# Multi-block transformer with recurrent, latent and grouped-query attention mixers

A Trainium2 kernel in Tile, and a series of changes to it. Each change is traced through the code, then its result is given.

The kernel builds a chain of mixers and feed-forward blocks over 256 tokens, held as two halves of 128 partitions. Most products with streamed weights are split by `weights` and `parts` into high and low F32R parts and summed by three TensorE matmuls in `mm3`; ScalarE and VectorE evacuate the `pm` and `tr` banks into the `slots` and `bigs` pools. Small pieces of work such as transposes, normalisations and attention jobs are closures in `pending`: `later` gives each a due time on the `pe_time` clock, `poll` emits due ones sorted by time after each `mm3`, and `need` forces out those that write a named key. An attention job runs as `start`, `finish` and `values`, and two neighbouring jobs share one bank that the odd job hands to `heads_out`. The emitted program order decides what each closure reads; the framework then adds the semaphores and the slot waits.

## The inputs

The reference program's inputs, by name, type and shape:

~~~text
x: float32 [1, 256, 1024]
positions: int32 [1, 256]
norm_mix_pre: float32 [2, 1024]
norm_mix_post: float32 [2, 1024]
norm_ffn_pre: float32 [2, 1024]
norm_ffn_post: float32 [2, 1024]
ev_w_in: float32 [1, 1024, 2048]
ev_w_out: float32 [1, 1024, 1024]
s5_a_re: float32 [1, 32, 64]
s5_a_im: float32 [1, 32, 64]
s5_log_dt: float32 [1, 32]
s5_b_re: float32 [1, 32, 64, 16]
s5_b_im: float32 [1, 32, 64, 16]
s5_c_re: float32 [1, 32, 16, 64]
s5_c_im: float32 [1, 32, 16, 64]
s5_d: float32 [1, 32, 16]
s5_w_glu: float32 [1, 512, 512]
od_w_in: float32 [1, 1024, 2048]
od_w_out: float32 [1, 1024, 1024]
rg_conv_w: float32 [1, 4, 1024]
rg_conv_b: float32 [1, 1024]
rg_w_r: float32 [1, 4, 256, 256]
rg_b_r: float32 [1, 1024]
rg_w_i: float32 [1, 4, 256, 256]
rg_b_i: float32 [1, 1024]
rg_lam: float32 [1, 1024]
ffn_w_gate: float32 [2, 1024, 2816]
ffn_w_up: float32 [2, 1024, 2816]
ffn_w_down: float32 [2, 2816, 1024]
mem_2: float32 [1, 256, 1024]
mem_norm_2: float32 [1024]
norm_mix_2: float32 [2, 1024]
norm_ffn_2: float32 [2, 1024]
w_out_2: float32 [2, 1536, 1024]
w_mem_kv_2: float32 [2, 1024, 1024]
memq_norm_2: float32 [2, 128]
memk_norm_2: float32 [2, 128]
w_gate_up_2: float32 [2, 1024, 5632]
w_down_2: float32 [2, 2816, 1024]
mla_w_in_2: float32 [1, 1024, 1216]
mla_q_a_norm_2: float32 [1, 384]
mla_w_q_b_2: float32 [1, 384, 1536]
mla_kv_a_norm_2: float32 [1, 256]
mla_w_kv_b_2: float32 [1, 256, 2048]
mla_q_norm_2: float32 [1, 192]
mla_k_norm_2: float32 [1, 192]
gqa_w_in_2: float32 [1, 1024, 2048]
gqa_q_norm_2: float32 [1, 128]
gqa_k_norm_2: float32 [1, 128]
~~~

## The kernel

This version passes the check below. Parts that the changes do not touch are left out, as marked.

~~~python
import math
from contextlib import ExitStack, contextmanager
import concourse.bass as bass
import concourse.tile as tile
from concourse import mybir
from concourse._compat import with_exitstack
from concourse.masks import make_identity
F32 = mybir.dt.float32
F32R = mybir.dt.float32r
I32 = mybir.dt.int32
AF = mybir.ActivationFunctionType
ALU = mybir.AluOpType
AX = mybir.AxisListType
PSUM = bass.MemoryType.PSUM
P = 128
D = 1024
KD = D // P
FF = 2816
EPS = 1e-6
HALVES = (0, 1)
ROUND = 12582912.0
TWO_PI_1 = 6.28125
TWO_PI_2 = 0.0019350051879882812
TWO_PI_3 = 3.0199159819842835e-07
SIN_MAX = 3.1415925
WALL_SIZE = (
    D * 2048 + 512 * 512 + D * D
    + D * 2048 + 2 * 4 * 256 * 256 + D * D
    + 2 * 3 * D * FF
    + D * 1216 + 384 * 1536 + 256 * 2048 + 1536 * D
    + D * 2048 + 1536 * D
    + 2 * D * D
    + 2 * 3 * D * FF
)
TUNE = {
    "mla_share": 0.5,
    "mla_share2": 0.0,
    "lru_share": 0.35,
    "mj0": 0.0,
    "mj1": 3.5,
    "mh0": 0.0,
    "mh1": 3.0,
    "mi0": 2.0,
    "mi1": 2.5,
    "gj0": 1.5,
    "gj1": 3.0,
    "gh0": 0.5,
    "gh1": 2.0,
    "fin": 4.5,
    "val": 0.8,
    "mkgo": 3.5,
    "mqgo": 1.0,
    "mkn": 2.0,
    "noden": 2.0,
    "nodego": 3.0,
    "ropen": 2.0,
    "ropego": 5.0,
    "kpego": 6.0,
    "gkn": 2.0,
    "gkgo": 4.0,
    "gqgo": 5.5,
    "resd": 1.0,
    "resd2": 1.0,
    "qk": 4.5,
    "dval": 0.8,
    "dfin": 5.5,
    "xbgo": 1.0,
    "conv": 2.0,
    "mem": 8.0,
    "rows": 2.0,
    "s5a": 0.0,
    "s5ad": 2.0,
    "s5b": 4.0,
    "s5bd": 2.0,
    "s5c": 4.0,
    "s5cd": 1.5,
    "tail0": 6,
    "tail1": 6,
    "tail2": 6,
    "tail3": 6,
    "tailf": 5,
    "s5o": 3.0,
    "s5t": 2.5,
    "s5g": 3.0,
    "tfd": 2.0,
}
COLS = {}
def _layout_cols():
    at = 0
    for name, n in (
        ("mix_pre0", 8), ("mix_pre1", 8), ("ffn_pre0", 8), ("ffn_pre1", 8),
        ("mix2_0", 8), ("mix2_1", 8), ("ffn2_0", 8), ("ffn2_1", 8), ("mem_norm", 8),
        ("q_a", 3), ("kv_a", 2), ("q_nope", 1), ("k_nope", 1),
        ("memq0", 1), ("memq1", 1), ("memk0", 1), ("memk1", 1),
        ("a_re", 16), ("a_im", 16), ("log_dt", 16),
        ("conv_w", 32), ("conv_b", 8), ("b_r", 8), ("b_i", 8), ("lam", 8),
        ("inv_freq", 8), ("in_half", 2),
    ):
        COLS[name] = (at, n)
        at += n
    return at
NCOLS = _layout_cols()
class Operand:
    def __init__(self, net, K):
        self.net, self.K = net, K
        self.quads = [None] * ((K + 3) // 4)
    def quad(self, k):
        if self.quads[k // 4] is None:
            self.quads[k // 4] = self.net.big(F32R)
        return self.quads[k // 4].rearrange("p (s k f) -> p s k f", s=2, k=4)
    def span(self, h, k, n=None):
        q, i = self.quad(k), k % 4
        k = i if n is None else slice(i, i + n)
        return [q[..., h * P : (h + 1) * P][:, s, k] for s in (0, 1)]
    def both(self, k, n=1):
        q, i = self.quad(k), k % 4
        return [q[:, s, i : i + n].rearrange("p k f -> p (k f)") for s in (0, 1)]
class Net:
    def __init__(self, ctx, tc, ins, plan):
# ... lines 120 to 129 left out
        self.const = e(tc.tile_pool(name="const", bufs=1))
        self.wraw = e(tc.tile_pool(name="wraw", bufs=4))
        self.wsp = e(tc.tile_pool(name="wsp", bufs=6))
        self.bigs = e(tc.tile_pool(name="bigs", bufs=11))
        self.slots = e(tc.tile_pool(name="slots", bufs=15))
        self.junk = e(tc.tile_pool(name="junk", bufs=1))
        self.small = e(tc.tile_pool(name="small", bufs=48))
        self.s5c = e(tc.tile_pool(name="s5c", bufs=1))
        self.rtab = e(tc.tile_pool(name="rtab", bufs=1))
        self.mm = e(tc.tile_pool(name="mm", bufs=6, space=PSUM))
        self.tr = e(tc.tile_pool(name="tr", bufs=2, space=PSUM))
    def name(self, base):
        self.n += 1
        return f"{base}{self.n}"
    def slot(self, dt=F32):
        return self.slots.tile([P, 512], dt, name=self.name("s"), tag="slot")
    def big(self, dt=F32):
        return self.bigs.tile([P, 2048], dt, name=self.name("b"), tag="big")
    def sm(self, n=1, dt=F32):
        t = self.small.tile([P, 16], dt, name=self.name("m"), tag="sm")
        return t[:, 0:n]
    def bank(self):
        return self.mm.tile([P, 512], F32, name=self.name("pm"), tag="pm")
    def tbank(self):
        return self.tr.tile([P, 512], F32, name=self.name("pt"), tag="pt")
    def junkt(self):
        return self.junk.tile([P, 512], F32, name=self.name("j"), tag="j")
    def col(self, name, i=0, n=1):
        at, _ = COLS[name]
        return self.cpk[:, at + i : at + i + n]
    def tt(self, out, a, b, op):
        return self.nc.vector.tensor_tensor(out=out, in0=a, in1=b, op=op)
    def mul(self, out, a, b):
        return self.tt(out, a, b, ALU.mult)
    def add(self, out, a, b):
        return self.tt(out, a, b, ALU.add)
    def sub(self, out, a, b):
        return self.tt(out, a, b, ALU.subtract)
    def ts(self, out, a, s1, op0, s2=None, op1=None):
        if op1 is None:
            return self.nc.vector.tensor_scalar(out=out, in0=a, scalar1=s1, scalar2=None, op0=op0)
        return self.nc.vector.tensor_scalar(out=out, in0=a, scalar1=s1, scalar2=s2, op0=op0, op1=op1)
    def stt(self, out, a, s, b, op0, op1):
        return self.nc.vector.scalar_tensor_tensor(out=out, in0=a, scalar=s, in1=b, op0=op0, op1=op1)
    def act(self, out, a, func=AF.Copy, **kw):
        if func == AF.Copy and not isinstance(kw.get("scale", 1.0), float):
            func = AF.Identity
        return self.nc.scalar.activation(out, a, func, **kw)
    def mmul(self, out, lhsT, rhs, start, stop):
        self.nc.tensor.matmul(out, lhsT, rhs, start=start, stop=stop)
        n = 1
        for d in rhs.shape[1:]:
            n *= d
        self.pe_time += max(n, 256) / 2400.0 if rhs.dtype == F32R else n / 600.0
    def transpose(self, out, a):
        self.nc.tensor.transpose(out, a, self.ident)
        self.pe_time += 0.107
    def later(self, delay, fn, writes=()):
        self.pending.append((self.pe_time + delay, fn, set(writes)))
    def poll(self, due=None):
        if self.running:
            return
        now = self.pe_time if due is None else due
        ready = [x for x in self.pending if x[0] <= now]
        if ready:
            self.pending = [x for x in self.pending if x[0] > now]
            self.emit(sorted(ready, key=lambda x: x[0]))
    def emit(self, items):
        was, self.running = self.running, True
        for _, fn, _ in items:
            fn()
        self.running = was
    def need(self, *keys):
        keys = set(keys)
        while any(x[2] & keys for x in self.pending):
            last = max(i for i, x in enumerate(self.pending) if x[2] & keys)
            items, self.pending = self.pending[: last + 1], self.pending[last + 1 :]
            self.emit(items)
    def flush(self):
        while self.pending:
            items, self.pending = self.pending, []
            self.emit(items)
    def raw_weights(self, specs):
        out = []
        i = 0
        while i < len(specs):
# ... lines 216 to 221 left out
            raw = self.wraw.tile([P, 1024], F32, name=self.name("wr"), tag="wr")
# ... lines 223 to 228 left out
    def weights(self, specs):
        out = []
        for raw, n, blocks in self.raw_weights(specs):
            hi = self.wsp.tile([P, 1024], F32R, name=self.name("wh"), tag="wh")
            lo = self.wsp.tile([P, 1024], F32R, name=self.name("wl"), tag="wl")
            self.relief += self.share
            if self.relief >= 1.0:
                self.relief -= 1.0
                self.nc.vector.tensor_copy(hi[:, :n], raw[:, :n])
            else:
                self.act(hi[:, :n], raw[:, :n])
            self.sub(lo[:, :n], raw[:, :n], hi[:, :n].bitcast(F32))
            out += [(hi[:, at : at + w], lo[:, at : at + w]) for at, w in blocks]
        return out
    def mm3(self, out, xs, ws, first, last):
        (xh, xl), (wh, wl) = xs, ws
        self.mmul(out, xh, wh, first, False)
        self.mmul(out, xh, wl, False, False)
        self.mmul(out, xl, wh, False, last)
        self.poll()
    def group(self, X, h, ws, n, order=None):
        order = list(range(X.K)) if order is None else order
        ps = None
        for k in order:
            self.need((X, h, k))
            if ps is None:
                ps = self.bank()[:, :n]
            self.mm3(ps, X.span(h, k), ws[k], k == order[0], k == order[-1])
        return ps
# ... lines 258 to 268 left out
    def linear_t(self, X, mat, c0, c1):
        banks = [self.bank() for _ in range((c1 - c0) // 256)]
        for k in range(0, X.K, 2):
            ws = self.weights([(mat, i * P, c0, c1) for i in (k, k + 1)])
            for i in (0, 1):
                self.by_weights(banks, X, k + i, ws[i])
        return banks
# ... lines 276 to 279 left out
        def go():
            ps = self.tbank()
            self.mmul(ps[:, 0:256], self.ones, d[:, 0:256], True, True)
            self.act(out[:, 0:256], ps[:, 0:256])
        self.later(TUNE["rows"], go, [("rows", out.name)])
        return out[:, 0:256], ("rows", out.name)
    def linear32(self, x, mat, c0, c1, sink):
        K = len(x[0])
        ps = [self.bank()[:, : c1 - c0] for h in HALVES]
        k = 0
        for raw, _, blocks in self.raw_weights([(mat, k * P, c0, c1) for k in range(K)]):
# ... lines 291 to 297 left out
    def linear(self, X, mat, c0, c1, sink, order=None, ahead=()):
        order = list(range(X.K)) if order is None else order
        ahead = list(ahead)
        ws = dict(zip(order, ahead + self.weights([(mat, k * P, c0, c1) for k in order[len(ahead) :]])))
        for h in HALVES:
            sink(h, self.group(X, h, ws, c1 - c0, order))
    def rsqrt(self, w, n, out=None):
        z = self.sm(n) if out is None else out
        self.nc.gpsimd.tensor_tensor(out=z, in0=w, in1=self.mhalf[:, 0:n], op=ALU.pow)
        return z
    def sumsq(self, src, width, scale=None):
# ... lines 309 to 314 left out
        if len(parts) == 1:
            self.ts(w, parts[0], EPS, ALU.add)
        else:
            self.ts(w, parts[0], parts[1], ALU.add, EPS, ALU.add)
        return w
    def to_features(self, X, h, k0, slices, gains=None, delay=None):
        for g in range(0, len(slices), 4):
            def go(g=g, part=slices[g : g + 4]):
                ps = self.tbank()
                for i, a in enumerate(part):
                    self.transpose(ps[:, i * P : (i + 1) * P], a)
                self.parts(X, h, k0 + g, ps, len(part), None if gains is None else gains[g : g + 4])
            self.later((TUNE["tfd"] if delay is None else delay) + 0.1 * g, go, [(X, h, k0 + k) for k in range(g, min(g + 4, len(slices)))])
    def transpose4(self, slices):
        pt = self.tbank()
        for i, a in enumerate(slices):
            self.transpose(pt[:, i * P : (i + 1) * P], a)
        return pt
    def parts(self, X, h, k, src, n, gains=None):
        hi, lo = X.span(h, k, n)
        src = src[:, : n * P].rearrange("p (k f) -> p k f", k=n)
        if gains is None:
            self.act(hi, src)
            self.sub(lo, src, hi.bitcast(F32))
        else:
            for i in range(n):
                self.act(hi[:, i], src[:, i], scale=gains[i])
                self.stt(lo[:, i], src[:, i], gains[i], hi[:, i].bitcast(F32), ALU.mult, ALU.subtract)
    def gains(self, name):
        return [self.col(name, i) for i in range(COLS[name][1])]
    def residual(self, X, h, ps, post, gains, last=False):
        x = self.x[h]
        halfs = [x[:, 0:512], x[:, 512:1024]]
        if post is not None:
# ... lines 349 to 356 left out
            for c in (0, 1):
                self.stt(halfs[c], mg[c], r, halfs[c], ALU.mult, ALU.add)
        else:
            delay = TUNE["resd2"]
            for c in (0, 1):
# ... lines 362 to 368 left out
    def load_post(self, i):
        tiles = []
        for c in (0, 1):
            t = self.slot()
            self.nc.sync.dma_start(out=t, in_=self.ins["gpost"][i, :, c * 512 : (c + 1) * 512])
            tiles.append(t)
        return tiles
    def ffn(self, X, r, gate, up, g_at, u_at, down, post, gains, last=False, aside=None):
        nc = self.nc
        HT = Operand(self, FF // P)
        wg = self.weights([(gate, k * P, g_at, g_at + 512) for k in range(KD)])
        wu = self.weights([(up, k * P, u_at, u_at + 512) for k in range(KD)])
        for h in HALVES:
            G, U = self.group(X, h, wg, 512), self.group(X, h, wu, 512)
# ... lines 383 to 389 left out
        for c0 in range(512, FF, 512):
            n = min(512, FF - c0)
            if n == 512:
                G, U = (self.linear_t(X, m, at + c0, at + c0 + n) for m, at in ((gate, g_at), (up, u_at)))
            else:
                G, U = [self.bank()], [self.bank()]
# ... lines 396 to 401 left out
            for i in range(n // 256):
# ... lines 403 to 409 left out
                self.heads_out(HT, c0 // P + 2 * i, t)
        gp = None if post is None else self.load_post(post)
        KF = FF // P
        self.flush()
        return self.rows_out(HT, down, range(KF), TUNE["tailf"], gp, gains, last)
    def rows_out(self, Y, mat, order, tail, gp, gains, last=False):
        acc = {}
        order = list(order)
        X, R = Operand(self, KD), [None, None]
        def tile(h, k, ws):
            self.need((Y, h, k))
            if h not in acc:
                acc[h] = [self.bank(), self.bank()]
            for c in (0, 1):
                self.mm3(acc[h][c], Y.span(h, k), ws[c], k == order[0], k == order[-1])
        def blocks(ks):
            ws = self.weights([(mat, k * P, c * 512, c * 512 + 512) for k in ks for c in (0, 1)])
            return {k: ws[2 * i : 2 * i + 2] for i, k in enumerate(ks)}
        first = order[: len(order) - tail]
        for i in range(0, len(first), 2):
            ws = blocks(first[i : i + 2])
            for k in ws:
                for h in HALVES:
                    tile(h, k, ws[k])
        ws = blocks(order[len(first) :])
        for h in HALVES:
            for k in ws:
                tile(h, k, ws[k])
            R[h] = self.residual(X, h, acc[h], gp, gains, last)
        return X, R
    def project_out(self, Y, mat, post, gains, order=None, tail=4):
        gp = None if post is None else self.load_post(post)
        return self.rows_out(Y, mat, range(Y.K) if order is None else order, tail, gp, gains)
    def sincos(self, ang, sin, cos, tmp):
        self.ts(tmp, ang, 1.0 / (2.0 * math.pi), ALU.mult, ROUND, ALU.add)
        self.ts(tmp, tmp, ROUND, ALU.subtract)
        for c in (TWO_PI_1, TWO_PI_2, TWO_PI_3):
            self.stt(ang, tmp, -c, ang, ALU.mult, ALU.add)
        self.ts(ang, ang, SIN_MAX, ALU.min, -SIN_MAX, ALU.max)
        self.act(sin, ang, AF.Sin)
        self.stt(tmp, ang, -1.0, ang, ALU.mult, ALU.max)
        self.ts(tmp, tmp, -1.0, ALU.mult, 0.5 * math.pi, ALU.add)
        self.act(cos, tmp, AF.Sin)
    def attention(self, jobs, Y):
        po = [None]
        def finish(i, p3, job, norm):
            if i % 2 == 0:
                po[0] = self.bank()
            bank = po[0]
            out = bank[:, (i % 2) * 256 : (i % 2 + 1) * 256]
            if len(self.open) and self.open[0] is norm:
                self.settle()
            pt = self.transpose4([p3[:, h, kt * P : (kt + 1) * P] for kt in (0, 1) for h in HALVES])
            pT = self.slot()
            self.act(pT, pt)
            def values():
                for kt in (0, 1):
                    self.mmul(out, job[2](kt), pT[:, kt * 256 : (kt + 1) * 256], kt == 0, kt == 1)
                if i % 2:
                    self.heads_out(Y, job[3] - 1, bank)
            self.later(TUNE["val"], values, keys(i, job))
        def start(i, job):
            ps = self.bank()
            s3 = ps.rearrange("p (h k) -> p h k", h=2)
            for h in HALVES:
                job[0](s3[:, h], h)
            scale = job[1] if isinstance(job[1], float) else [job[1](h) for h in HALVES]
            m, l, rl = self.sm(2), self.sm(2), self.sm(2)
            self.nc.vector.tensor_reduce(out=m, in_=s3, axis=AX.X, op=ALU.max)
            if isinstance(scale, float):
                self.ts(m, m, -scale, ALU.mult)
            else:
                for h in HALVES:
                    self.stt(m[:, h : h + 1], m[:, h : h + 1], -1.0, scale[h], ALU.mult, ALU.mult)
            self.settle()
            p3 = self.slot().rearrange("p (h k) -> p h k", h=2)
            for h in HALVES:
                self.act(
                    p3[:, h], s3[:, h], AF.Exp, bias=m[:, h : h + 1],
                    scale=scale if isinstance(scale, float) else scale[h], accum_out=l[:, h : h + 1],
                )
            def norm():
                self.nc.vector.reciprocal(rl, l)
                for h in HALVES:
                    self.ts(p3[:, h], p3[:, h], rl[:, h : h + 1], ALU.mult)
            self.open.append(norm)
            self.later(TUNE["fin"], lambda: finish(i, p3, job, norm), keys(i, job))
        def keys(i, job):
            return [(Y, h, job[3] - j) for h in HALVES for j in range(i % 2 + 1)]
        return [(lambda i=i, job=job: start(i, job), keys(i, job)) for i, job in enumerate(jobs)]
    def spread(self, items, delay, step):
        for i, (fn, writes) in enumerate(items):
            self.later(delay + i * step, fn, writes)
    def settle(self):
        while self.open:
            self.open.pop(0)()
    def heads_out(self, Y, k, src, scale=1.0):
        hi, lo = Y.both(k, 2)
        self.act(hi, src, scale=scale)
        if scale == 1.0:
            self.sub(lo, src, hi.bitcast(F32))
        else:
            self.stt(lo, src, scale, hi.bitcast(F32), ALU.mult, ALU.subtract)
    def head_sumsq(self, src, nh, dh, r=None):
# ... lines 514 to 519 left out
        if nh > 4:
# ... lines 521 to 523 left out
            )
        for i in range(nh if nh <= 4 else 0):
            self.act(sq[:, i * dh : (i + 1) * dh], src[:, i * dh : (i + 1) * dh], AF.Square, scale=scale, accum_out=w[:, i : i + 1])
        self.ts(w, w, EPS, ALU.add)
        return w
    def normed_heads(self, out, src, nh, dh, r, delay, then, writes):
        rs = self.rsqrt(self.head_sumsq(src, nh, dh, r), nh)
        def scaled():
            f = self.sm(nh)
            self.ts(f, rs, r, ALU.mult)
            self.mul(*(t.rearrange("p (n d) -> p n d", n=nh) for t in (out, src)), f.unsqueeze(2).to_broadcast([P, nh, dh]))
            then()
        self.later(delay, scaled, writes)
    def memory_kv(self, i, split, X, between):
        R = self.mem_r
        linear = self.linear if split else self.linear32
        kv = self.big()
        KT, V = ([kv[:, n * 512 : (n + 1) * 512] for n in ns] for ns in ((0, 1), (2, 3)))
        def k_sink(h, ps):
            ke = self.slot()
            def go():
                pt = self.transpose4([ke[:, n * P : (n + 1) * P] for n in range(4)])
                for j in (0, 1):
# ... lines 547 to 550 left out
                    )
            self.normed_heads(ke, ps, 4, 128, R[h], TUNE["mkn"], lambda: self.later(TUNE["mkgo"], go, [("mem_kv", i)]), [("mem_kv", i)])
        def v_sink(h, ps):
            self.act(V[h], ps, scale=R[h])
        linear(X, f"w_mem_kv{i}", 0, 512, k_sink)
        if split:
            ahead = self.weights([(f"w_mem_kv{i}", k * P, 512, 1024) for k in range(4)])
            between()
            linear(X, f"w_mem_kv{i}", 512, 1024, v_sink, ahead=ahead)
        else:
            between()
            linear(X, f"w_mem_kv{i}", 512, 1024, v_sink)
        return KT, V
    def head_factors(self, src, r):
        sc = self.sm(4)
        self.ts(sc, self.rsqrt(self.head_sumsq(src, 4, 128, r), 4), r, ALU.mult, 128.0 ** -0.5, ALU.mult)
        return sc
# ... lines 568 to 573 left out
            def go():
                pt = self.transpose4([qe[:, n * P : (n + 1) * P] for n in range(4)])
                qT = self.slot()
                self.act(qT, pt, scale=self.col(f"memq{i}"))
                state["q"][h] = qT
            self.later(TUNE["mqgo"], go, [("mem_q", i)])
        return sink
    def memory_jobs(self, i, state, kv, k0):
        KT, V = kv
        def job(n):
            def scores(o, h):
                self.need(("mem_kv", i), ("mem_q", i))
                k = KT[n // 2][:, (n % 2) * 256 : (n % 2 + 1) * 256]
                self.mmul(o, state["q"][h][:, n * P : (n + 1) * P], k, True, True)
            scale = lambda h: state["s"][h][:, n : n + 1]
            return scores, scale, lambda kt: V[kt][:, n * P : (n + 1) * P], k0 + n
        return [job(n) for n in range(4)]
    def axial(self, t, C, S, nh, dh):
        q = dh // 4
# ... lines 593 to 609 left out
    def first_operand(self, src, gain, step=0.0):
        X = Operand(self, KD)
        def go(h, g):
            t = self.slot()
            self.nc.sync.dma_start(out=t, in_=self.ins[src][h, :, g * 512 : (g + 1) * 512])
            self.parts(X, h, 4 * g, t, 4, self.gains(gain)[4 * g : 4 * g + 4])
# ... lines 616 to 619 left out
    def remember(self):
        self.mem_x = self.first_operand("memT", "mem_norm", TUNE["mem"])
    def memory_whole(self):
        X = []
# ... lines 624 to 631 left out
    def memory_factors(self):
        for h in HALVES:
            rows = [self.slot() for _ in range(2)]
            for g in (0, 1):
                self.nc.sync.dma_start(out=rows[g], in_=self.ins["mem"][h, :, g * 512 : (g + 1) * 512])
            r = self.const.tile([P, 1], F32, name=f"mem_r{h}")
            self.mem_r.append(self.rsqrt(self.sumsq(rows, D), 1, r))
    def cst(self, n=16):
        return self.s5c.tile([P, n], F32, name=self.name("c"), tag=self.name("ct"))
    def s5_exps(self):
# ... lines 642 to 650 left out
        self.lru_e = self.const.tile([P, 8], F32, name="lru_e")
# ... lines 652 to 654 left out
    def s5_angles(self):
        s1, c1, tmp = self.cst(), self.cst(), self.cst()
        self.sincos(self.s5_base[0], s1, c1, tmp)
        self.s5_turn = s1, c1, tmp
    def s5_setup(self):
# ... lines 660 to 664 left out
        def cmul(x, y, out=None):
            r, i = (cst(), cst()) if out is None else out
            self.mul(r, x[0], y[0])
            self.mul(tmp, x[1], y[1])
            self.sub(r, r, tmp)
            self.mul(i, x[0], y[1])
            self.mul(tmp, x[1], y[0])
            self.add(i, i, tmp)
            return r, i
# ... lines 674 to 699 left out
        t1, t2 = tb[:, 0:1024], tb[:, 1024:2048]
        def spread(t, x, f, n):
            x, f = v4(x), f.rearrange("p (n b) -> p n b", b=16)
            f = f if f.shape[1] == n else f.to_broadcast([P, n, 16])
            x = x if x.shape[1] == n else x.to_broadcast([P, n, 16, 16])
            self.mul(v4(t[:, : n * 256]), x, f.unsqueeze(3).to_broadcast([P, n, 16, 16]))
        def pad(dst, src, n):
            d = dst.rearrange("p (b n q c) -> p n b q c", b=16, n=n, q=2)
            for g in (0, 1):
                self.act(d[:, :, :, g], v4(src), scale=self.col("in_half", g))
# ... lines 710 to 736 left out
        def turn(i):
            for g in range(4):
                pt = self.transpose4([self.CA[i][:, n * P : (n + 1) * P] for n in range(4 * g, 4 * g + 4)])
                self.act(self.BA[i][:, g * 512 : (g + 1) * 512], pt)
            pad(self.CA[i], (cw_re, cw_im)[i], 4)
# ... lines 742 to 758 left out
        EF = self.big().rearrange("p (i b j) -> p i b j", i=2, b=16)
# ... lines 760 to 778 left out
    def s5_states(self, U2):
        H = [None, None]
        v = lambda t: t.rearrange("p (b j) -> p b j", b=8)
        def states(g):
            S = [self.bank(), self.bank()]
# ... lines 784 to 787 left out
            E, F = self.E[:, 8 * g : 8 * g + 8], self.F[:, 8 * g : 8 * g + 8]
# ... lines 789 to 795 left out
            G = []
# ... lines 797 to 804 left out
            E, F = E[:, :, 0:63], F[:, :, 0:63]
# ... lines 806 to 815 left out
    def s5_out(self, U2, H, Y, keys):
# ... lines 817 to 832 left out
        YS = Operand(self, 4)
# ... lines 834 to 876 left out
    def even_mixer(self, X):
# ... lines 878 to 884 left out
        R = []
# ... lines 886 to 902 left out
        pos_i = pool.tile([P, 2], I32, name="pos_i")
        nc.sync.dma_start(out=pos_i, in_=self.ins["pos"])
        pos = pool.tile([P, 2], F32, name="pos")
        nc.vector.tensor_copy(pos, pos_i)
        ang, self.rsin, self.rcos, tmp = (pool.tile([P, 16], F32, name=n) for n in ("ang", "rsin", "rcos", "rtmp"))
# ... lines 908 to 911 left out
        bias = self.const.tile([P, 512], F32, name="dil_bias")
# ... lines 913 to 916 left out
        def qk(h, ps, out):
            t = self.slot()
            self.act(t, ps, scale=R[h])
            self.rope(h, t)
            self.later(TUNE["qk"], lambda: out(self.transpose4([t[:, i * P : (i + 1) * P] for i in range(4)])), ["qk"])
        def q_sink(h, ps):
            qk(h, ps, lambda pt: self.act(qT[h], pt, scale=0.125))
        def k_sink(h, ps):
            def out(pt):
                for g in (0, 1):
                    self.act(
                        kT[g].rearrange("p (i t) -> p i t", i=2)[:, :, h * P : (h + 1) * P],
                        pt[:, g * 256 : (g + 1) * 256].rearrange("p (i t) -> p i t", i=2),
                    )
            qk(h, ps, out)
        def v_sink(h, ps):
            self.act(vz[h], ps, scale=R[h])
# ... lines 934 to 937 left out
        Y = Operand(self, KD)
# ... lines 939 to 944 left out
        def between():
            self.need("qk")
            self.dilated_attention(qT, kT, vz, bias, Y)
            keys = [(Y, h, k) for h in HALVES for k in range(4, 8)]
            self.need("s5")
            self.later(TUNE["s5o"], lambda: self.s5_out(U2, H, Y, keys), keys)
        self.mem_kv = [self.memory_kv(0, False, whole, between)]
        return self.project_out(Y, "ev_w_out", 0, "ffn_pre0", tail=TUNE["tail0"])
    def dilated_attention(self, qT, kT, vz, bias, Y):
        nc = self.nc
        def soft(ps, nh, nk, b):
# ... lines 956 to 966 left out
            return p3
        def finish(g, e, j, p0, p1, po):
            i = 2 * g + j
            rows = slice(e * 64, e * 64 + 64)
            pt = self.transpose4([p0[:, i], p1[:, j, 0:P], p1[:, j, P:256]])
            pT = self.slot()
            self.act(pT[:, 0:384], pt[:, 0:384])
            o = po[rows, j * 256 : (j + 1) * 256]
            hd = slice((2 * i + e) * 64, (2 * i + e) * 64 + 64)
            def values():
                self.mmul(o, vz[0][:, hd], pT[:, 0:256], True, False)
                self.mmul(o[:, P:256], vz[1][:, hd], pT[:, 256:384], False, True)
                if e == 1 and j == 1:
                    self.heads_out(Y, 2 * g, po)
            self.later(TUNE["dval"], values, [(Y, h, 2 * g + b) for h in HALVES for b in (0, 1)])
        p0 = []
        for e in (0, 1):
            ps = self.bank()
            rows = slice(e * 64, e * 64 + 64)
            for i in range(4):
# ... lines 987 to 991 left out
        for g in (0, 1):
            po = self.bank()
            for e in (0, 1):
                ps = self.bank()
                rows = slice(e * 64, e * 64 + 64)
                for j in (0, 1):
# ... lines 998 to 1002 left out
                for j in (0, 1):
                    self.later(
                        TUNE["dfin"], lambda a=(g, e, j, p0[e], p1, po): finish(*a), [(Y, h, 2 * g + b) for h in HALVES for b in (0, 1)]
                    )
                self.poll()
    def odd_mixer(self, X, R):
# ... lines 1009 to 1011 left out
        m4, hbr, hbi, s, s2 = (self.const.tile([P, 8], F32, name=n) for n in ("m4", "hbr", "hbi", "lru_s", "lru_s2"))
# ... lines 1013 to 1031 left out
            def go():
                pt = self.transpose4([t[:, i * P : (i + 1) * P] for i in range(4)])
                for i in range(4):
                    self.act(
                        xb[:, i, h * P : (h + 1) * P].rearrange("p (j r) -> p r j", r=4),
                        pt[:, i * P : (i + 1) * P].rearrange("p (r j) -> p r j", r=4),
                    )
            self.later(TUNE["xbgo"], go, [("xb", 0)])
        XH, XL = self.big(F32R), self.big(F32R)
# ... lines 1041 to 1053 left out
        self.need(key)
        for i, bank in enumerate(banks):
            for j in (0, 1):
                for h in HALVES:
                    at = slice(h * P, (h + 1) * P)
                    self.mul(
                        xb[:, 4 + 2 * i + j, at].rearrange("p (j r) -> p r j", r=4),
                        bank[:, j * 256 + h * P : j * 256 + (h + 1) * P].rearrange("p (r j) -> p r j", r=4),
                        rows[:, at].rearrange("p (r j) -> p r j", r=4),
                    )
# ... lines 1064 to 1067 left out
        def gate(c):
            for bank in self.linear_t(X, "od_w_in", 1024 + c * 512, 1536 + c * 512):
                z = self.slot()
                self.mul(two(z), two(bank), both)
                gz.append(z)
        ta, ti = v8(self.big()), v8(self.big())
        def gates(b):
# ... lines 1075 to 1077 left out
            for q, (dst, bias) in enumerate(((ta, hbr), (ti, hbi))):
                ps = self.bank()
                for m in (0, 1):
                    o = ps[:, m * 256 : (m + 1) * 256]
# ... lines 1082 to 1090 left out
        def decays(c):
            for n in range(4 * c, 4 * c + 4):
                self.ts(la[:, n], ta[:, n], 1.0, ALU.add, m4[:, n : n + 1], ALU.mult)
            for n in range(4 * c, 4 * c + 4):
                self.act(ta[:, n], la[:, n], AF.Exp)
            for n in range(4 * c, 4 * c + 4, 2):
                self.act(la[:, n : n + 2], la[:, n : n + 2], AF.Tanh, scale=-0.5)
# ... lines 1098 to 1111 left out
        def recur():
            for n in range(0, 8, 2):
                self.act(la[:, n : n + 2], la[:, n : n + 2], AF.Sqrt, scale=0.25)
            for n in range(0, 8, 2):
# ... lines 1116 to 1119 left out
                for k in (n, n + 1):
                    nc.vector.tensor_tensor_scan(out=hs[:, k], data0=ta[:, k], data1=ti[:, k], initial=0.0, op0=ALU.mult, op1=ALU.add)
        self.mem_kv.append(self.memory_kv(1, True, self.mem_x, recur))
        Y = Operand(self, KD)
        self.share = 0.0
        for i, z in enumerate(gz):
# ... lines 1126 to 1129 left out
            self.heads_out(Y, 2 * i, z)
        return self.project_out(Y, "od_w_out", 2, "ffn_pre1", tail=TUNE["tail1"])
    def rope_tables(self, src, dim, nq):
        nt = 8 * dim // 512
# ... lines 1134 to 1138 left out
        for i, who in enumerate(("q", "k")):
            for h in HALVES:
                C, S = (self.rtab.tile([P, dim], F32, name=self.name("rt"), tag=f"rt{who}{h}{j}") for j in range(2))
# ... lines 1142 to 1145 left out
    def mla_layer(self, X, R):
        tabs = self.rope_tables("rope64", 64, 8)
        CQ, CKV = Operand(self, 3), Operand(self, 2)
        rq, rkv = [None, None], [None, None]
        kpT = self.slot()
        Y = Operand(self, 12)
        def latent(Z, rz, n, gain):
            def f(h, ps):
                z = self.slot()
                self.act(z[:, : n * P], ps[:, : n * P], scale=R[h])
                rz[h] = self.rsqrt(self.sumsq([z[:, : n * P]], n * P), 1)
                self.to_features(Z, h, 0, [z[:, i * P : (i + 1) * P] for i in range(n)], self.gains(gain))
            return f
        kv_latent = latent(CKV, rkv, 2, "kv_a")
        def kv_sink(h, ps):
# ... lines 1161 to 1166 left out
            self.nc.vector.tensor_copy(t[:, 64:128], t[:, 0:64])
            self.later(TUNE["kpego"], lambda: self.act(kpT[:, h * P : (h + 1) * P], self.transpose4([t[:, 0:P]])[:, 0:P]), ["kpe"])
        self.linear(X, "mla_w_in", 0, 384, latent(CQ, rq, 3, "q_a"))
        self.linear(X, "mla_w_in", 384, 704, kv_sink)
        mem = {}
        self.linear(X, "mla_w_in", 704, 1216, self.q_mem_sink(0, R, mem))
        qT, kT, V = self.big(), self.big(), self.big()
        qpT = [self.slot(), self.slot()]
        V3 = V.rearrange("p (t d) -> p t d", t=2)
        head = lambda T: T.rearrange("p (n t) -> p n t", n=8)
        def nope_sink(T, rz, gain, n0, key):
            def sink(h, ps):
                t = self.slot()
                def go():
                    pt = self.transpose4([t[:, i * P : (i + 1) * P] for i in range(4)])
                    self.act(
                        head(T)[:, n0 : n0 + 4, h * P : (h + 1) * P], pt.rearrange("p (n t) -> p n t", n=4), scale=self.col(gain)
                    )
                self.normed_heads(t, ps, 4, 128, rz[h], TUNE["noden"], lambda: self.later(TUNE["nodego"], go, [(key, n0)]), [(key, n0)])
            return sink
        def rope_sink(h, ps):
            t = self.slot()
            def turn():
                o = self.axial(t, *tabs["q", h], 8, 64)
                self.later(TUNE["ropego"], lambda: self.act(qpT[h], self.transpose4([o[:, i * P : (i + 1) * P] for i in range(4)])), ["qpe"])
            self.normed_heads(t, ps, 8, 64, rq[h], TUNE["ropen"], turn, ['qpe'])
        def v_sink(c):
            def sink(h, ps):
                self.act(V3[:, h, c * 512 : (c + 1) * 512], ps, scale=rkv[h])
            return sink
        def job(n):
            def scores(o, h):
                self.need("kpe", "qpe", ("k", n // 4 * 4), ("q", n // 4 * 4))
                e = slice((n % 2) * 64, (n % 2) * 64 + 64)
                self.mmul(o, head(qT)[:, n, h * P : (h + 1) * P], head(kT)[:, n], True, False)
                self.mmul(o, qpT[h][e, (n // 2) * P : (n // 2 + 1) * P], kpT[e, 0:256], False, True)
            return scores, 192.0 ** -0.5, lambda kt: V3[:, kt, n * P : (n + 1) * P], n
        jobs = self.attention(self.memory_jobs(0, mem, self.mem_kv[0], 8) + [job(n) for n in range(8)], Y)
        self.share = TUNE["mla_share"]
        self.linear(CKV, "w_kv_b", 0, 512, nope_sink(kT, rkv, "k_nope", 0, "k"))
        self.linear(CQ, "w_q_b", 1024, 1536, rope_sink)
        self.spread(jobs[0:4], TUNE["mj0"], TUNE["mj1"])
        self.linear(CQ, "w_q_b", 0, 512, nope_sink(qT, rq, "q_nope", 0, "q"))
        self.linear(CKV, "w_kv_b", 1024, 1536, v_sink(0))
        self.linear(CKV, "w_kv_b", 512, 1024, nope_sink(kT, rkv, "k_nope", 4, "k"))
        self.spread(jobs[4:8], TUNE["mh0"], TUNE["mh1"])
        self.linear(CQ, "w_q_b", 512, 1024, nope_sink(qT, rq, "q_nope", 4, "q"))
        self.linear(CKV, "w_kv_b", 1536, 2048, v_sink(1))
        self.spread(jobs[8:12], TUNE["mi0"], TUNE["mi1"])
        self.share = TUNE["mla_share2"]
        out = self.project_out(Y, "w_out2_0", None, "ffn2_0", [8, 9, 10, 11, 0, 1, 2, 3, 4, 5, 6, 7], TUNE["tail2"])
        self.share = 0.0
        return out
    def gqa_layer(self, X, R):
        tabs = self.rope_tables("rope128", 128, 8)
        Y = Operand(self, 12)
        qT, kT, V = self.big(), self.slot(), self.slot()
        head = lambda T, n: T.rearrange("p (n t) -> p n t", n=n)
        qs = [[None, None], [None, None]]
        def kv_sink(h, ps):
            t = self.slot()
            def turn():
                o = self.axial(t, *tabs["k", h], 2, 128)
                def go():
                    pt = self.transpose4([o[:, i * P : (i + 1) * P] for i in (0, 1)])
                    self.act(head(kT, 2)[:, :, h * P : (h + 1) * P], pt[:, 0:256].rearrange("p (n t) -> p n t", n=2))
                self.later(TUNE["gkgo"], go, ["gk"])
            self.normed_heads(t[:, 0:256], ps[:, 0:256], 2, 128, R[h], TUNE["gkn"], turn, ['gk'])
            self.act(V[:, h * 256 : (h + 1) * 256], ps[:, 256:512], scale=R[h])
        def q_sink(c):
            def sink(h, ps):
                qs[c][h] = self.head_factors(ps, R[h])
                t = self.axial(ps, *tabs["q", h], 4, 128)
                def go():
                    pt = self.transpose4([t[:, i * P : (i + 1) * P] for i in range(4)])
                    self.act(head(qT, 8)[:, 4 * c : 4 * c + 4, h * P : (h + 1) * P], pt.rearrange("p (n t) -> p n t", n=4))
                self.later(TUNE["gqgo"], go, [("gq", c)])
            return sink
        mem = {}
        def job(n):
            g = n // 4
            def scores(o, h):
                self.need("gk", ("gq", g))
                self.mmul(o, head(qT, 8)[:, n, h * P : (h + 1) * P], head(kT, 2)[:, g], True, True)
            scale = lambda h: qs[g][h][:, n % 4 : n % 4 + 1]
            v = lambda kt: V[:, kt * 256 + g * P : kt * 256 + (g + 1) * P]
            return scores, scale, v, n
        jobs = self.attention([job(n) for n in range(8)] + self.memory_jobs(1, mem, self.mem_kv[1], 8), Y)
        self.linear(X, "gqa_w_in", 1024, 1536, kv_sink)
        self.linear(X, "gqa_w_in", 0, 512, q_sink(0))
        self.linear(X, "gqa_w_in", 512, 1024, q_sink(1))
        self.spread(jobs[0:4], TUNE["gj0"], TUNE["gj1"])
        self.linear(X, "gqa_w_in", 1536, 2048, self.q_mem_sink(1, R, mem))
        self.spread(jobs[4:12], TUNE["gh0"], TUNE["gh1"])
        return self.project_out(Y, "w_out2_1", None, "ffn2_1", tail=TUNE["tail3"])
    def run(self):
        nc, ins = self.nc, self.ins
        c = self.const
        self.ident = c.tile([P, P], F32, name="ident")
        make_identity(nc, self.ident)
        self.ones = c.tile([P, P], F32, name="ones")
        nc.vector.memset(self.ones, 1.0)
        self.cpk = c.tile([P, NCOLS], F32, name="cpk")
        nc.sync.dma_start(out=self.cpk, in_=ins["cpk"])
        self.mhalf = c.tile([P, 8], F32, name="mhalf")
        nc.vector.memset(self.mhalf, -0.5)
        self.x = [c.tile([P, D], F32, name=f"x{h}") for h in HALVES]
        X = self.first_operand("xT", "mix_pre0")
        X, R = self.even_mixer(X)
        self.dump("x_a", X, R)
        X, R = self.ffn(X, R, "gate0", "up0", 0, 0, "down0", 1, "mix_pre1", aside=self.remember)
        self.dump("x_b", X, R)
        X, R = self.odd_mixer(X, R)
        self.dump("x_c", X, R)
        X, R = self.ffn(X, R, "gate1", "up1", 0, 0, "down1", 3, "mix2_0")
        self.dump("x_d", X, R)
        X, R = self.mla_layer(X, R)
        self.dump("x_e", X, R)
        X, R = self.ffn(X, R, "gu2_0", "gu2_0", 0, FF, "down2_0", None, "mix2_1")
        self.dump("x_f", X, R)
        X, R = self.gqa_layer(X, R)
        self.dump("x_g", X, R)
        self.ffn(X, R, "gu2_1", "gu2_1", 0, FF, "down2_1", None, None, last=True)
    def dump(self, name, X, R):
        if name in self.ins:
            for h in HALVES:
                self.nc.sync.dma_start(out=self.ins[name][h], in_=self.x[h])
_INS = {
# ... lines 1295 to 1297 left out
    "xT": (2, P, D),
    "mem": (2, P, D),
    "memT": (2, P, D),
    "pos": (P, 2),
# ... lines 1302 to 1308 left out
@with_exitstack
def network_kernel(ctx: ExitStack, tc: tile.TileContext, ins: dict, plan: list):
    Net(ctx, tc, ins, plan).run()
def _token_order():
    import numpy as np
    p = np.arange(P)
    return np.concatenate([h * P + 4 * (p % 32) + p // 32 for h in HALVES])
# ... lines 1316 to 1336 left out
def kernel(**inputs):
# ... lines 1338 to 1343 left out
    for name, shape in _INS.items():
        dt = I32 if name == "pos" else F32
        aps[name] = nc.dram_tensor(f"in_{name}_dram", shape, dt, kind="ExternalInput").ap()
    aps["out"] = nc.dram_tensor("out_0_dram", (2, P, D), F32, kind="ExternalOutput").ap()
# ... lines 1348 to 1353 left out
def _arrays(a, plan):
# ... lines 1355 to 1392 left out
    def feats(v):
        return v.reshape(-1, P).T
    cpk = np.zeros((P, NCOLS), f32)
    def put(name, v):
        at, n = COLS[name]
        cpk[:, at : at + n] = v
# ... lines 1399 to 1425 left out
    x = a["x"][0][order]
    mem = a["mem_2"][0]
    for name, v in (("x", x), ("mem", mem)):
        out[name] = np.ascontiguousarray(v.reshape(2, P, D))
        out[name + "T"] = np.ascontiguousarray(v.reshape(2, P, KD, P).transpose(0, 3, 2, 1).reshape(2, P, D))
# ... lines 1431 to 1434 left out
    for n in ("b_re", "b_im", "c_re", "c_im"):
        v = a["s5_" + n][0]
        v = v if n[0] == "b" else v.transpose(0, 2, 1)
        bc.append(v.reshape(16, 2, 64, 16).transpose(1, 2, 0, 3).reshape(P, 256))
    out["s5_bc"] = np.concatenate(bc, axis=1)
# ... lines 1440 to 1443 left out
    def swap(g):
        return g.reshape(2, 2, -1)[:, ::-1].reshape(-1)
# ... lines 1446 to 1456 left out
~~~

## The check

Each version is built for the chip and then run in the instruction-level simulator with its race detector on. The run must end, and the outputs must be finite and agree with the reference within bounds. A version can fail by a data race (a PSUM bank conflict among them), a semaphore race, a deadlock, NaN or inf, wrong values, a read of memory that it has not written, or a refusal by the build. The simulator fills memory that was never written with NaN and refuses most reads of bytes that still belong to an earlier tile. Tile gives a tile its slot at its first write; tiles of one tag take their slots in the order in which the code first writes them, while other ready work may be reordered; a deadlock over slots is found when the kernel is built.

## Change 1, to the kernel above

~~~diff
--- before.py
+++ after.py
@@ -33,15 +33,15 @@
     + 2 * 3 * D * FF
 )
 TUNE = {
-    "mla_share": 0.5,
-    "mla_share2": 0.0,
+    "mla_share": 0,
+    "mla_share2": 0.25,
     "lru_share": 0.35,
-    "mj0": 0.0,
-    "mj1": 3.5,
+    "mj0": 4.5,
+    "mj1": 4,
     "mh0": 0.0,
-    "mh1": 3.0,
+    "mh1": 4.5,
     "mi0": 2.0,
-    "mi1": 2.5,
+    "mi1": 3.0,
     "gj0": 1.5,
     "gj1": 3.0,
     "gh0": 0.5,
~~~

The change edits only `TUNE`: the weight-split shares of `mla_layer` move to its output projection, and the delay `mj0` and the steps that spread its attention jobs grow. Two things are to be checked: whether both `finish` calls of each job pair, with their `values`, use one bank through `po[0]` at the new spacing, and whether the live `p3` and `pT` tiles fit the `slots` pool.

`spread` makes jobs due at fixed steps on `pe_time`. With T0 and T1 the clock at the first two calls, memory jobs 0 to 3 are due at T0+4.5, +8.5, +12.5 and +16.5, and job 4 at T1. Between the calls run fourteen 512-column `mm3`, 8.96 together. The closures emitted there add eight four-block transposes, 3.42 (two each for `("k", 0)`, `qpe`, `("q", 0)` and `finish`), and eight 256-column F32 products, 3.41 (three `start`, one `values`). T1 is T0+15.8, so job 4 starts before job 3.

Each `finish` is due 4.5 after its `start`, so the order is 2, 4, 3. Finish 4 puts a new bank into `po[0]`; finish 3 is odd, takes it, and its `values` calls `heads_out` for block 10 on it. Block 10 receives head 0's product instead of memory head 2's.

Of fifteen `slot` buffers, `kpT`, `qpT` and the memory queries hold five; even three `p3`, two `pT` and four `nope_sink` tiles open at once would make only fourteen. The slots fit, but `Y` is finite and wrong.

Verdict: it gives wrong values.

Result: the version gave wrong values.

~~~text
output 0 (1, 256, 1024): relative error 7.389e-01 (under 2e-2 is asked for); farthest at (0, 215, 676): -23.065345764160156 for 17.038061141967773
~~~

## Change 2, to the kernel above

~~~diff
--- before.py
+++ after.py
@@ -33,15 +33,15 @@
     + 2 * 3 * D * FF
 )
 TUNE = {
-    "mla_share": 0.5,
-    "mla_share2": 0.0,
+    "mla_share": 0,
+    "mla_share2": 0.25,
     "lru_share": 0.35,
-    "mj0": 0.0,
-    "mj1": 3.5,
+    "mj0": 4.5,
+    "mj1": 4,
     "mh0": 0.0,
-    "mh1": 3.0,
+    "mh1": 4.5,
     "mi0": 2.0,
-    "mi1": 2.5,
+    "mi1": 3.0,
     "gj0": 1.5,
     "gj1": 3.0,
     "gh0": 0.5,
@@ -53,9 +53,9 @@
     "mkn": 2.0,
     "noden": 2.0,
     "nodego": 3.0,
-    "ropen": 2.0,
+    "ropen": 2.5,
     "ropego": 5.0,
-    "kpego": 6.0,
+    "kpego": 3.0,
     "gkn": 2.0,
     "gkgo": 4.0,
     "gqgo": 5.5,
@@ -79,6 +79,7 @@
     "tail2": 6,
     "tail3": 6,
     "tailf": 5,
+    "mord": 1,
     "s5o": 3.0,
     "s5t": 2.5,
     "s5g": 3.0,
@@ -451,11 +452,11 @@
         self.ts(tmp, tmp, -1.0, ALU.mult, 0.5 * math.pi, ALU.add)
         self.act(cos, tmp, AF.Sin)
     def attention(self, jobs, Y):
-        po = [None]
+        po = {}
         def finish(i, p3, job, norm):
             if i % 2 == 0:
-                po[0] = self.bank()
-            bank = po[0]
+                po[i] = self.bank()
+            bank = po[i - i % 2]
             out = bank[:, (i % 2) * 256 : (i % 2 + 1) * 256]
             if len(self.open) and self.open[0] is norm:
                 self.settle()
@@ -1201,20 +1202,29 @@
                 self.mmul(o, head(qT)[:, n, h * P : (h + 1) * P], head(kT)[:, n], True, False)
                 self.mmul(o, qpT[h][e, (n // 2) * P : (n // 2 + 1) * P], kpT[e, 0:256], False, True)
             return scores, 192.0 ** -0.5, lambda kt: V3[:, kt, n * P : (n + 1) * P], n
-        jobs = self.attention(self.memory_jobs(0, mem, self.mem_kv[0], 8) + [job(n) for n in range(8)], Y)
+        mo = TUNE["mord"]
+        mj, hj = self.memory_jobs(0, mem, self.mem_kv[0], 8), [job(n) for n in range(8)]
+        jl = {0: mj + hj, 1: hj[:4] + mj + hj[4:], 2: hj + mj}[mo]
+        korder = {0: [8, 9, 10, 11, 0, 1, 2, 3, 4, 5, 6, 7], 1: [0, 1, 2, 3, 8, 9, 10, 11, 4, 5, 6, 7], 2: list(range(12))}[mo]
+        jobs = self.attention(jl, Y)
         self.share = TUNE["mla_share"]
         self.linear(CKV, "w_kv_b", 0, 512, nope_sink(kT, rkv, "k_nope", 0, "k"))
         self.linear(CQ, "w_q_b", 1024, 1536, rope_sink)
-        self.spread(jobs[0:4], TUNE["mj0"], TUNE["mj1"])
+        if mo == 0:
+            self.spread(jobs[0:4], TUNE["mj0"], TUNE["mj1"])
         self.linear(CQ, "w_q_b", 0, 512, nope_sink(qT, rq, "q_nope", 0, "q"))
         self.linear(CKV, "w_kv_b", 1024, 1536, v_sink(0))
         self.linear(CKV, "w_kv_b", 512, 1024, nope_sink(kT, rkv, "k_nope", 4, "k"))
-        self.spread(jobs[4:8], TUNE["mh0"], TUNE["mh1"])
+        self.spread(jobs[4 * (mo == 0) :][:4], TUNE["mh0"], TUNE["mh1"])
+        if mo == 1:
+            self.spread(jobs[4:8], TUNE["mj0"], TUNE["mj1"])
         self.linear(CQ, "w_q_b", 512, 1024, nope_sink(qT, rq, "q_nope", 4, "q"))
         self.linear(CKV, "w_kv_b", 1536, 2048, v_sink(1))
-        self.spread(jobs[8:12], TUNE["mi0"], TUNE["mi1"])
+        self.spread(jobs[8 if mo < 2 else 4 :][:4], TUNE["mi0"], TUNE["mi1"])
+        if mo == 2:
+            self.spread(jobs[8:12], TUNE["mj0"], TUNE["mj1"])
         self.share = TUNE["mla_share2"]
-        out = self.project_out(Y, "w_out2_0", None, "ffn2_0", [8, 9, 10, 11, 0, 1, 2, 3, 4, 5, 6, 7], TUNE["tail2"])
+        out = self.project_out(Y, "w_out2_0", None, "ffn2_0", korder, TUNE["tail2"])
         self.share = 0.0
         return out
     def gqa_layer(self, X, R):
~~~

The change retimes `mla_layer`, lets `mord` place the memory jobs between the two groups of head jobs with a matching `korder`, and keys `po` by pair. Two things are to be checked: whether the `po` banks live beside `acc` and the score banks can all be served by the six `pm` buffers, and whether each `self.need` in `scores` finds every producer not yet emitted.

`bank()` draws on six `pm` buffers. A score bank lives inside `start`, a `po` bank from the even `values` to the odd `values`. Up to `project_out` at most four are open at once: `group` banks, which `normed_heads` holds until `scaled` is emitted, `po` banks and one score bank. In `rows_out` the second `tile` call brings `acc` to four banks. Finish 3 and its `values` are emitted in the two polls of the first call, so only `po[6]` is open then, and it closes before `po[8]` opens. Job 11 is due 11.0 after the third `spread`, while finish 10 is due past 14.0: the last score bank is gone before `po[10]` opens. The peak is at most six, and `po[i - i % 2]` names the pair's own bank.

`need` sees only closures still in `pending`, not those taken into the same batch. Counted from the first `w_kv_b` linear, the last `qpe` is emitted at 15.8 and the last `("q", 0)` at 17.9; the spreads come at 18.4. The last `("q", 4)` is emitted at 40.6, and job 8 is due at 44.7. No producer is left out.

Verdict: it passes the check.

Result: the version passed the check.

## Change 3, to the kernel above

This one passes the check and is taken as given; a later change starts from it.

~~~diff
--- before.py
+++ after.py
@@ -79,6 +79,7 @@
     "tail2": 6,
     "tail3": 6,
     "tailf": 5,
+    "mord": 0,
     "s5o": 3.0,
     "s5t": 2.5,
     "s5g": 3.0,
@@ -1201,20 +1202,29 @@
                 self.mmul(o, head(qT)[:, n, h * P : (h + 1) * P], head(kT)[:, n], True, False)
                 self.mmul(o, qpT[h][e, (n // 2) * P : (n // 2 + 1) * P], kpT[e, 0:256], False, True)
             return scores, 192.0 ** -0.5, lambda kt: V3[:, kt, n * P : (n + 1) * P], n
-        jobs = self.attention(self.memory_jobs(0, mem, self.mem_kv[0], 8) + [job(n) for n in range(8)], Y)
+        mo = TUNE["mord"]
+        mj, hj = self.memory_jobs(0, mem, self.mem_kv[0], 8), [job(n) for n in range(8)]
+        jl = {0: mj + hj, 1: hj[:4] + mj + hj[4:], 2: hj + mj}[mo]
+        korder = {0: [8, 9, 10, 11, 0, 1, 2, 3, 4, 5, 6, 7], 1: [0, 1, 2, 3, 8, 9, 10, 11, 4, 5, 6, 7], 2: list(range(12))}[mo]
+        jobs = self.attention(jl, Y)
         self.share = TUNE["mla_share"]
         self.linear(CKV, "w_kv_b", 0, 512, nope_sink(kT, rkv, "k_nope", 0, "k"))
         self.linear(CQ, "w_q_b", 1024, 1536, rope_sink)
-        self.spread(jobs[0:4], TUNE["mj0"], TUNE["mj1"])
+        if mo == 0:
+            self.spread(jobs[0:4], TUNE["mj0"], TUNE["mj1"])
         self.linear(CQ, "w_q_b", 0, 512, nope_sink(qT, rq, "q_nope", 0, "q"))
         self.linear(CKV, "w_kv_b", 1024, 1536, v_sink(0))
         self.linear(CKV, "w_kv_b", 512, 1024, nope_sink(kT, rkv, "k_nope", 4, "k"))
-        self.spread(jobs[4:8], TUNE["mh0"], TUNE["mh1"])
+        self.spread(jobs[4 * (mo == 0) :][:4], TUNE["mh0"], TUNE["mh1"])
+        if mo == 1:
+            self.spread(jobs[4:8], TUNE["mj0"], TUNE["mj1"])
         self.linear(CQ, "w_q_b", 512, 1024, nope_sink(qT, rq, "q_nope", 4, "q"))
         self.linear(CKV, "w_kv_b", 1536, 2048, v_sink(1))
-        self.spread(jobs[8:12], TUNE["mi0"], TUNE["mi1"])
+        self.spread(jobs[8 if mo < 2 else 4 :][:4], TUNE["mi0"], TUNE["mi1"])
+        if mo == 2:
+            self.spread(jobs[8:12], TUNE["mj0"], TUNE["mj1"])
         self.share = TUNE["mla_share2"]
-        out = self.project_out(Y, "w_out2_0", None, "ffn2_0", [8, 9, 10, 11, 0, 1, 2, 3, 4, 5, 6, 7], TUNE["tail2"])
+        out = self.project_out(Y, "w_out2_0", None, "ffn2_0", korder, TUNE["tail2"])
         self.share = 0.0
         return out
     def gqa_layer(self, X, R):
~~~

## Change 4, on top of change 2

~~~diff
--- before.py
+++ after.py
@@ -53,9 +53,9 @@
     "mkn": 2.0,
     "noden": 2.0,
     "nodego": 3.0,
-    "ropen": 2.5,
+    "ropen": 2.0,
     "ropego": 5.0,
-    "kpego": 3.0,
+    "kpego": 6.0,
     "gkn": 2.0,
     "gkgo": 4.0,
     "gqgo": 5.5,
@@ -452,11 +452,11 @@
         self.ts(tmp, tmp, -1.0, ALU.mult, 0.5 * math.pi, ALU.add)
         self.act(cos, tmp, AF.Sin)
     def attention(self, jobs, Y):
-        po = {}
+        po = [None]
         def finish(i, p3, job, norm):
             if i % 2 == 0:
-                po[i] = self.bank()
-            bank = po[i - i % 2]
+                po[0] = self.bank()
+            bank = po[0]
             out = bank[:, (i % 2) * 256 : (i % 2 + 1) * 256]
             if len(self.open) and self.open[0] is norm:
                 self.settle()
~~~

The change restores `ropen` and `kpego` to 2.0 and 6.0 and replaces the `po` dictionary in `attention` with a one-element list, keeping `mord` at 1. Two things are to be checked: whether no other pair's even `finish` replaces `po[0]` between the two `finish` calls of a pair, and whether `kpT` and `qpT` are written before `scores` reads them.

Under `mord` 1 the spreads of `jobs[0:4]` and `jobs[4:8]` follow each other with no matmul between, so both count from one clock value. Jobs 0 to 3 are due at 0, 4.5, 9.0 and 13.5, jobs 4 to 7 at 4.5, 8.5, 12.5 and 16.5. `poll` emits by due time, list order on a tie, so the starts run 0, 1, 4, 5, 2, 6, 3, 7. Each `finish` is due 4.5 after its `start` and keeps that order.

Finish 2 stores a bank in `po[0]`, finish 6 replaces it, and finish 3 reads the replacement. The `values` of job 6 fill its left half, those of job 3 its right half, and then `heads_out(Y, 2, bank)` copies both. Block 2 of `Y` receives memory head 2's product; the bank with job 2's own product is never copied.

`kpT` is written 6.0 after `kv_sink`, inside the 10.24 of the memory-query linear. The last `qpT` write is emitted 15.2 after the first `w_kv_b` linear begins; the spreads come at 18.4. These inputs are ready, but `Y` is finite and wrong.

Verdict: it gives wrong values.

Result: the version gave wrong values.

~~~text
output 0 (1, 256, 1024): relative error 7.442e-01 (under 2e-2 is asked for); farthest at (0, 98, 17): 9.804922103881836 for -30.44024658203125
~~~

## Change 5, on top of change 2

~~~diff
--- before.py
+++ after.py
@@ -53,9 +53,9 @@
     "mkn": 2.0,
     "noden": 2.0,
     "nodego": 3.0,
-    "ropen": 2.5,
+    "ropen": 2.0,
     "ropego": 5.0,
-    "kpego": 3.0,
+    "kpego": 6.0,
     "gkn": 2.0,
     "gkgo": 4.0,
     "gqgo": 5.5,
~~~

The change sets `ropen` back to 2.0 and `kpego` back to 6.0, leaving the job order and the keyed `po` as they are. Two things are to be checked: whether the `kpe` and `qpe` closures are emitted before any `scores` that reads `kpT` or `qpT`, and whether the shifted emission order lets every `slot` and `pm` tile obtain its buffer.

The `kpe` closure is due 6.0 after `kv_sink`. The linear that follows, columns 704 to 1216, runs sixteen `mm3` of 0.64, 10.24 in all, and polls after each, so `kpT` is written before any attention job is spread. Counted from the first `w_kv_b` linear, the second `rope_sink` runs at 6.8; its scaling is due at 8.8 and emitted at 9.2, its `qpe` closure is due at 14.6 and emitted at 15.2. The spreads come at 18.4, so both operands are written before any `scores`.

At the spreads only the two `("k", 4)` scalings are pending. Five `slot` tiles stay open: `kpT`, two `qpT` and two memory queries. The peak adds four `p3`, two `pT` and one `nope_sink` tile, twelve of fifteen.

For `pm`, `rows_out` holds four `acc` banks once its second `tile` call runs. The pair at `po[2]` closes in the first call, and `po[6]` closes before `po[8]` opens. Job 11's score bank is released before `po[10]` opens, so the peak is at most six and every tile gets its buffer.

Verdict: it passes the check.

Result: the version passed the check.

## Change 6, on top of change 3

~~~diff
--- before.py
+++ after.py
@@ -79,7 +79,7 @@
     "tail2": 6,
     "tail3": 6,
     "tailf": 5,
-    "mord": 0,
+    "mord": 1,
     "s5o": 3.0,
     "s5t": 2.5,
     "s5g": 3.0,
~~~

The change sets `mord` to 1, so the memory jobs of `mla_layer` are listed and spread after the first four head jobs and `korder` follows. Two things are to be checked: whether `po[0]` still names the pair's own bank at each odd `finish` when two spreads are pending together, and whether every `Y` block is written before `rows_out` reads it in the new `korder`.

With `mo` at 1, `jobs[0:4]` are heads 0 to 3 and `jobs[4:8]` the memory heads, and both spreads are called at one clock value. The first four are due at 0, 3.0, 6.0 and 9.0, the next four at 0, 3.5, 7.0 and 10.5. `poll` sorts by due time and keeps list order on a tie, so the starts run 0, 4, 1, 5, 2, 6, 3, 7, and each `finish` follows 4.5 after its `start`.

Finish 0 stores a bank in `po[0]`, finish 4 replaces it, and finish 1 writes into the right half of job 4's bank. Its first matmul has `start` set, which, as the Trainium skill's page "PSUM — Partial Sum Buffer" states, clears bits and not data, so job 4's left half stays. `heads_out(Y, 0, bank)` then puts memory head 0 into block 0. Finish 6 does the same to block 2.

`keys` names both blocks for an odd job, and `tile` calls `self.need((Y, h, k))` before each read, so in the new `korder` every block is written first. Blocks 0 and 2 hold wrong data, which the projection sums.

Verdict: it gives wrong values.

Result: the version gave wrong values.

~~~text
output 0 (1, 256, 1024): relative error 8.771e-01 (under 2e-2 is asked for); farthest at (0, 70, 1018): 22.995054244995117 for -22.195167541503906
~~~
